# A change to a kernel

A Trainium2 kernel in Tile for eight cores. Each change is traced through the code before it is run; then its result is given, and at the end why.

## The inputs

From the reference program:

~~~python
D_MODEL = 1024
BATCH = 1
SEQ = 2048
DEPTH = 1
N_MEM = 256
RMS_EPS = 1e-6
RG_HEADS = 8
RG_HEAD_DIM = 64
RG_W = RG_HEADS * RG_HEAD_DIM
CONV_WIDTH = 4
LRU_C = 8.0
DA_HEADS = 4
DA_HEAD_DIM = 64
DA_V_DIM = 2 * DA_HEAD_DIM
DA_W = DA_HEADS * DA_V_DIM
LAYER_INDEX = 1
LAMBDA_INIT = 0.8 - 0.6 * math.exp(-0.3 * (LAYER_INDEX - 1))
Q_BLOCK = 128
XA_HEADS = 4
XA_HEAD_DIM = 128
XA_W = XA_HEADS * XA_HEAD_DIM
D_MIX = RG_W + DA_W + XA_W
IN_SPLITS = [RG_W, RG_W,
             DA_HEADS * 2 * DA_HEAD_DIM, DA_HEADS * 2 * DA_HEAD_DIM,
             DA_W, DA_W,
             XA_W, XA_W]
D_IN = sum(IN_SPLITS)
kernel_name = "hymba_style_rglru_diffattn_memxattn_layer"
_first_inputs = setup_float32
_narrow_inputs = setup_float32
~~~

The reference program's inputs, by name, type and shape, before any split over the cores:

~~~text
x: bfloat16 [1, 2048, 1024]
mem: bfloat16 [1, 256, 1024]
g_pre: bfloat16 [1024]
g_mem: bfloat16 [1024]
w_in: bfloat16 [1024, 4096]
w_mem_kv: bfloat16 [1024, 1024]
conv_w: bfloat16 [4, 512]
conv_b: bfloat16 [512]
w_rg_a: bfloat16 [8, 64, 64]
b_rg_a: bfloat16 [512]
w_rg_x: bfloat16 [8, 64, 64]
b_rg_x: bfloat16 [512]
lru_lambda: bfloat16 [512]
lambda_q1: bfloat16 [64]
lambda_k1: bfloat16 [64]
lambda_q2: bfloat16 [64]
lambda_k2: bfloat16 [64]
g_subln: bfloat16 [128]
w_out: bfloat16 [1536, 1024]
g_post: bfloat16 [1024]
~~~

## The kernel

This version passes the check below.

~~~python
import math
import ml_dtypes
import numpy as np
from concourse import bass, mybir
from concourse.replica_groups import get_cc_xor_peer_info
F32 = mybir.dt.float32
BF = mybir.dt.bfloat16
I32 = mybir.dt.int32
AF = mybir.ActivationFunctionType
OP = mybir.AluOpType
AX = mybir.AxisListType
ET = mybir.EngineType
POOL = ET.Pool
LAMBDA_INIT = 0.8 - 0.6 * math.exp(-0.3 * 0)
EPS = 1e-6
RGX, RGG, DQ, DK, DV, DG, XQ, XG = range(8)
SAFE_PROD = (8.0 * 60.0) ** 2
NEG = -1e30
def input_shard_spec():
    return {}
def kernel(tc, ins, outs):
    from contextlib import ExitStack
    nc = tc.nc
    out = outs[0]
    x, mem = ins["x"], ins["mem"]
    sp, act, dve, pe, pool = nc.sync, nc.scalar, nc.vector, nc.tensor, nc.gpsimd
    pid = nc.partition_id()
    h = pid // 2
    j = pid % 2
    ident_np = np.eye(128, dtype=np.float32)
    tri_np = np.triu(np.ones((128, 128), dtype=np.float32))
    neg_np = (1.0 - np.tril(np.ones((128, 128), dtype=np.float32))) * NEG
    cbf = nc.inline_tensor(np.concatenate([ident_np, tri_np, neg_np], axis=1).astype(ml_dtypes.bfloat16), name="cbf_tab")
    jt = np.zeros((8, 128, 4), dtype=np.float32)
    for r in range(8):
        jt[r, :, 0] = r % 2
        jt[r, :, 1] = 1 - r % 2
        jt[r, :, 2] = (1 - r % 2) * NEG
    jtab = nc.inline_tensor(jt, name="j_tab")
    with ExitStack() as es:
        big = es.enter_context(tc.sbuf_pool(name="big", bufs=1))
        wk = es.enter_context(tc.sbuf_pool(name="wk", bufs=2))
        def T(shape, dt, name):
            return big.tile(shape, dt, name=name)
        k_par = [T([128, 1024], BF, f"k_par{m}") for m in range(2)]
        v_par = T([128, 8, 130], BF, "v_par")
        tail_par = T([128, 8, 4], BF, "tail_par")
        carr = T([128, 2, 20], F32, "carr")
        yRA = T([128, 2, 4, 2, 128], BF, "yRA")
        yRD = [T([128, 4, 128], BF, f"yRD{c}") for c in range(2)]
        G = [T([128, 8, 1024], BF, f"G{c}") for c in range(2)]
        consts = T([128, 384], BF, "consts")
        ident, tri, negm = consts[:, 0:128], consts[:, 128:256], consts[:, 256:384]
        jv = T([128, 4], F32, "jv")
        w = T([128, 8, 8, 128], BF, "w")
        wkv = T([128, 8, 2, 128], BF, "wkv")
        wo = T([128, 12, 1024], BF, "wo")
        prow_g = T([16, 128], BF, "prow_g")
        prow = T([16, 128], BF, "prow")
        lamr = T([128, 4, 64], BF, "lamr")
        wga = T([128, 128], BF, "wga")
        wgx = T([128, 128], BF, "wgx")
        gpost = T([128, 1024], BF, "gpost")
        xres = T([128, 2, 1024], BF, "xres")
        early_cm = tc.sbuf_pool(name="early", bufs=1)
        early = early_cm.__enter__()
        xn = early.tile([128, 8, 1024], BF, name="xn")
        memn = T([128, 2, 1024], BF, "memn")
        xv = x[0].rearrange("(i j p) d -> p j i d", j=2, p=128)
        wv = ins["w_in"].rearrange("(k p) (g h f) -> p k h g f", p=128, g=8, h=4)
        def load_x(q):
            sp.dma_start(out=xn[:, 2 * q : 2 * q + 2, :], in_=xv[:, bass.ds(j, 1), 2 * q : 2 * q + 2, :].rearrange("p a i d -> p (a i) d"))
        def load_w(g):
            sp.dma_start(out=w[:, :, g, :], in_=wv[:, :, bass.ds(h, 1), g, :].rearrange("p k a f -> p k (a f)"))
        act.dma_start(out=consts[:], in_=cbf[:, :])
        act.dma_start(out=prow_g[0:8, :], in_=ins["g_pre"].rearrange("(k p) -> k p", p=128))
        act.dma_start(out=prow_g[8:16, :], in_=ins["g_mem"].rearrange("(k p) -> k p", p=128))
        wkvv = ins["w_mem_kv"].rearrange("(k p) (g h f) -> p k h g f", p=128, g=2, h=4)
        load_x(0)
        load_x(1)
        load_x(2)
        load_w(RGX)
        load_x(3)
        for g in (DK, DV, DQ):
            load_w(g)
        sp.dma_start(out=memn[:], in_=mem[0].rearrange("(b p) d -> p b d", p=128))
        for g in range(2):
            sp.dma_start(out=wkv[:, :, g, :], in_=wkvv[:, :, bass.ds(h, 1), g, :].rearrange("p k a f -> p k (a f)"))
        for g in (XQ, RGG, DG, XG):
            load_w(g)
        wov = ins["w_out"].rearrange("(k p) d -> p k d", p=128)
        xr = x[0].rearrange("(c h j p) d -> p c h j d", c=2, h=4, j=2)
        def load_wo(k):
            pool.memset(wo[0:1, k, 0:1], 0.0)
            sp.dma_start(out=wo[:, k : k + 2, :], in_=wov[:, k : k + 2, :])
        def load_post():
            pool.memset(gpost[0:1, 0:1], 0.0)
            sp.dma_start(out=gpost[:], in_=ins["g_post"].rearrange("(a f) -> a f", a=1).broadcast_to([128, 1024]))
            for c in range(2):
                sp.dma_start(out=xres[:, c, :], in_=xr[:, c, bass.ds(h, 1), bass.ds(j, 1), :].rearrange("p a b d -> p (a b d)"))
        pool.dma_start(out=jv[:], in_=jtab[bass.ds(pid, 1), :, :].rearrange("a p f -> (a p) f"))
        pool.memset(prow[:], 0.0)
        pool.dma_start(out=prow[0:4, :], in_=ins["conv_w"][:, bass.ds(h * 128, 128)])
        for n, nm in enumerate(["conv_b", "b_rg_a", "b_rg_x", "lru_lambda"]):
            pool.dma_start(out=prow[4 + n : 5 + n, :], in_=ins[nm].rearrange("(a f) -> a f", a=1)[:, bass.ds(h * 128, 128)])
        pool.dma_start(out=prow[8:9, :], in_=ins["g_subln"].rearrange("(a f) -> a f", a=1))
        pool.memset(wga[:], 0.0)
        pool.memset(wgx[:], 0.0)
        for t, nm in ((wga, "w_rg_a"), (wgx, "w_rg_x")):
            for e in range(2):
                pool.dma_start(out=t[64 * e : 64 * e + 64, 64 * e : 64 * e + 64], in_=ins[nm][bass.ds(h * 2 + e, 1), :, :].rearrange("a p f -> (a p) f"))
        for n, nm in enumerate(["lambda_q1", "lambda_k1", "lambda_q2", "lambda_k2"]):
            pool.dma_start(out=lamr[:, n, :], in_=ins[nm].rearrange("(a f) -> a f", a=1).broadcast_to([128, 64]))
        eps_c = T([128, 1], F32, "eps_c")
        dve.memset(eps_c[:], EPS)
        c16 = T([128, 1], F32, "c16")
        dve.memset(c16[:], 0.0625)
        ind = T([128, 4], BF, "ind")
        dve.memset(ind[:], 0.0)
        dve.memset(ind[0:64, 0:1], 1.0)
        dve.memset(ind[64:128, 1:2], 1.0)
        dve.memset(ind[:, 2:3], 0.5 ** 0.5)
        ones3 = T([3, 1], BF, "ones3")
        dve.memset(ones3[:], 1.0)
        psS = es.enter_context(tc.psum_pool(name="psS", bufs=4))
        psO = es.enter_context(tc.psum_pool(name="psO", bufs=1))
        def stile(dt=F32, n=512):
            return psS.tile([128, n], dt, name="s_ps", tag="s")
        hnT = T([128, 8, 1024], BF, "hnT")
        memT = T([128, 8, 256], BF, "memT")
        k_own = [T([128, 1024], BF, f"k_own{m}") for m in range(2)]
        v_own = T([128, 8, 130], BF, "v_own")
        tail_own = T([128, 8, 4], BF, "tail_own")
        qz = [T([128, 1024], BF, f"qz{m}") for m in range(2)]
        xqT = T([128, 1024], BF, "xqT")
        kmT = T([128, 256], BF, "kmT")
        vm = T([128, 2, 130], BF, "vm")
        sg = {g: T([128, 1024], BF, f"sg{g}") for g in (RGG, DG, XG)}
        rgx = T([128, 8, 132], BF, "rgx")
        yA = T([128, 2, 4, 2, 128], BF, "yA")
        yD = [T([128, 4, 128], BF, f"yD{c}") for c in range(2)]
        pool.memset(v_own[:, :, 128:130], 1.0)
        pool.memset(vm[:, :, 128:130], 1.0)
        for m in range(2):
            oh = slice(64 - 64 * m, 128 - 64 * m)
            for t in (k_own[m], k_par[m]):
                pool.memset(t[oh, :], 0.0)
                pool.memset(t[64 - 64 * m : 65 - 64 * m, :], 1.0)
        ss = T([128, 16], F32, "ss")
        rst = T([128, 16], F32, "rst")
        pG = T([128, 16], F32, "pG")
        gpre, gmem = pG[:, 0:8], pG[:, 8:16]
        def blk(t, b0, n, f=128):
            return t.rearrange("p (b f) -> p b f", f=f)[:, b0 : b0 + n, :]
        def rsqrt_mean(o, s, n):
            act.activation(o, s, AF.Ln, scale=1.0 / n, bias=eps_c[:])
            act.activation(o, o, AF.Exp, scale=-0.5)
        def norm_stats(src, blks, base, late=False):
            hb = []
            for n, b in enumerate(blks):
                sq = wk.tile([128, 1024], BF, name="sqk", tag="sqk")
                col = ss[:, base + b : base + b + 1]
                if n % 2:
                    dve.scalar_tensor_tensor(sq[:], src[:, b, :], 1.0, src[:, b, :], OP.mult, OP.mult, accum_out=col)
                else:
                    act.activation(sq[:], src[:, b, :], AF.Square, accum_out=col)
                if n % 2:
                    rsqrt_mean(rst[:, base + b - 1 : base + b + 1], ss[:, base + b - 1 : base + b + 1], 1024)
                    for bb in (b - 1, b):
                        t = src[:, bb, :] if late else early.tile([128, 1024], BF, name="hn", tag="hn", bufs=4)
                        dve.tensor_scalar(t if late else t[:], src[:, bb, :], rst[:, base + bb : base + bb + 1], None, OP.mult)
                        hb.append(t)
            return hb
        def norm_tr(hb, dstT, g, col0):
            W = len(hb) * 128
            for dk in range(8):
                ps = stile(BF, 1024)
                for b, t in enumerate(hb):
                    pe.transpose(ps[:, b * 128 : b * 128 + 128], t[:, dk * 128 : dk * 128 + 128], ident)
                o = dstT[:, dk, col0 : col0 + W]
                if dk % 2:
                    act.activation(o, ps[:, 0:W], AF.Copy, scale=g[:, dk : dk + 1])
                else:
                    dve.tensor_scalar(o, ps[:, 0:W], g[:, dk : dk + 1], None, OP.mult)
        def projT(g, hf):
            ps = stile()
            for dk in range(8):
                pe.matmul(ps[:], w[:, dk, g, :], hnT[:, dk, hf * 512 : hf * 512 + 512], start=dk == 0, stop=dk == 7)
            return ps
        def gate_half(g, hf):
            ps = projT(g, hf)
            th = wk.tile([128, 512], BF, name="th", tag="th")
            act.activation(th[:], ps[:], AF.Tanh, scale=0.5)
            dve.scalar_tensor_tensor(sg[g][:, hf * 512 : hf * 512 + 512], th[:], 1.0, ps[:], OP.add, OP.mult)
        def gate(g):
            for hf in range(2):
                gate_half(g, hf)
        def proj_k(hf):
            cs = slice(hf * 512, hf * 512 + 512)
            ps = projT(DK, hf)
            act.copy(k_own[0][0:64, cs], ps[0:64, :])
            dve.tensor_copy(k_own[1][64:128, cs], ps[64:128, :])
        def proj_v(hf):
            ps = stile()
            for b in range(4):
                for dk in range(8):
                    pe.matmul(ps[:, b * 128 : b * 128 + 128], hnT[:, dk, (4 * hf + b) * 128 : (4 * hf + b) * 128 + 128], w[:, dk, DV, :], start=dk == 0, stop=dk == 7)
            dve.tensor_copy(v_own[:, 4 * hf : 4 * hf + 4, 0:128], blk(ps[:], 0, 4))
        def proj_x(hf):
            ps = projT(RGX, hf)
            act.copy(rgx[:, 4 * hf : 4 * hf + 4, 4:132], blk(ps[:], 0, 4))
            act.copy(tail_own[:, 4 * hf : 4 * hf + 4, :], blk(ps[:], 0, 4)[:, :, 124:128])
        es.enter_context(tc.manual_schedule())
        act.preload_act_table_set("natural_log_exp_and_others")
        pps = stile(BF, 1024)
        pe.transpose(pps[:, 0:16], prow_g[:], ident[0:16, 0:16])
        dve.tensor_copy(pG[:], pps[:, 0:16])
        hb = norm_stats(xn, (0, 1, 2, 3), 0)
        norm_tr(hb, hnT, gpre, 0)
        hb = norm_stats(xn, (4, 5, 6, 7), 0)
        proj_x(0)
        proj_k(0)
        norm_tr(hb, hnT, gpre, 512)
        early_cm.__exit__(None, None, None)
        rgp = es.enter_context(tc.sbuf_pool(name="rgp", bufs=1, reuse_waits="tile"))
        def R(shape, dt, name):
            return rgp.tile(shape, dt, name=name)
        proj_x(1)
        with tc.collective(
            replica_groups=[list(range(8))],
            shared_outs=[k_par[0][:], k_par[1][:], v_par[:], tail_par[:], carr[:], yRA[:], yRD[0][:], yRD[1][:], G[0][:], G[1][:]],
            sems=8,
        ) as cc:
            s_t, s_kv, s_c, s_a, s_y0, s_y1, s_g0, s_g1 = cc.sems
            s_y, s_g = (s_y0, s_y1), (s_g0, s_g1)
            def arms():
                for arm in tc.SwitchCoreId([POOL], n=256):
                    def peer(x, arm=arm):
                        p = get_cc_xor_peer_info(arm.logical, x, node_id_4=arm.node_id_4)
                        return p, bin(p.peer_dma_mask).count("1")
                    yield arm, arm.logical % 8, peer
            def send(p, dst, src, sem):
                cc.remote_dma(dst, src, remote_sem=sem, pid=p.peer_pid, routing_id=p.peer_routing_id, dma_engine_mask=p.peer_dma_mask)
            for arm, me, peer in arms():
                p, n = peer(1)
                send(p, tail_par[:], tail_own[:], s_t)
                cc.wait_inc(s_t, n, acquire=[tail_par[:]])
            for m in range(2):
                pool.memset(qz[m][64 - 64 * m : 128 - 64 * m, :], 0.0)
            proj_k(1)
            pT = T([128, 16], F32, "pT")
            pps = stile(BF, 1024)
            pe.transpose(pps[:, 0:16], prow[:], ident[0:16, 0:16])
            dve.tensor_copy(pT[:], pps[:, 0:16])
            cw = pT[:, 0:4]
            cb, ba, bx, lrl, gsub = (pT[:, 4 + n : 5 + n] for n in range(5))
            drv = T([128, 8], F32, "drv")
            ba2, bx2, m4sp, m512sp, gs4, lamn, m8sp = (drv[:, n : n + 1] for n in range(7))
            dve.tensor_scalar(ba2, ba, 0.5, None, OP.mult)
            dve.tensor_scalar(bx2, bx, 0.5, None, OP.mult)
            tps = T([128, 9, 4], BF, "tps")
            dve.memset(tps[:, 0, :], 0.0)
            dve.tensor_copy(tps[:, 1:9, :], tail_par[:])
            hal = T([128, 8, 4], F32, "hal")
            dve.tensor_scalar(hal[:], tps[:, 0:8, :], jv[:, 1:2], None, OP.mult)
            dve.scalar_tensor_tensor(rgx[:, :, 0:4], tps[:, 1:9, :], jv[:, 0:1], hal[:], OP.mult, OP.add)
            xc = R([128, 8, 128], F32, "xc")
            xcb = R([128, 1024], BF, "xcb")
            dve.tensor_scalar(xc[:], rgx[:, :, 4:132], cw[:, 3:4], cb, OP.mult, OP.add)
            for k in (2, 1, 0):
                o = xc[:] if k else blk(xcb[:], 0, 8)
                dve.scalar_tensor_tensor(o, rgx[:, :, 1 + k : 129 + k], cw[:, k : k + 1], xc[:], OP.mult, OP.add)
            proj_v(0)
            proj_v(1)
            for arm, me, peer in arms():
                p, n = peer(1)
                for m in range(2):
                    hr = slice(64 * m, 64 * m + 64)
                    send(p, k_par[m][hr, :], k_own[m][hr, :], s_kv)
                send(p, v_par[:], v_own[:], s_kv)
            bq = T([128, 8], F32, "bq")
            nk = T([128, 8], F32, "nk")
            def norms2(pair, col):
                sk = wk.tile([128, 1024], BF, name="sqk", tag="sqk")
                for m in range(2):
                    hr = slice(64 * m, 64 * m + 64)
                    pool.tensor_mul(sk[hr, :], pair[m][hr, :], pair[m][hr, :])
                def mm():
                    ps = stile()
                    for b in range(8):
                        pe.matmul(ps[:, 2 * b : 2 * b + 2], sk[:, b * 128 : b * 128 + 128], ind[:, 0:2], start=True, stop=True)
                    dve.tensor_reduce(col, ps[:, 0:16].rearrange("p (b m) -> p m b", m=2), AX.X, OP.max)
                return mm
            def norms1(src, n, col):
                sk = wk.tile([128, 1024], BF, name="sqk", tag="sqk")
                pool.tensor_mul(sk[:, 0 : 128 * n], src, src)
                def mm():
                    ps = stile()
                    for b in range(n):
                        pe.matmul(ps[:, b : b + 1], sk[:, b * 128 : b * 128 + 128], ind[:, 2:3], start=True, stop=True)
                    dve.tensor_reduce(col, ps[:, 0:n], AX.X, OP.max)
                return mm
            cown = T([128, 20], F32, "cown")
            dve.memset(cown[:, 18:20], 0.0)
            mm_k = norms2(k_own, cown[:, 16:18])
            load_wo(0)
            hb = norm_stats(memn, (0, 1), 8, True)
            sp1 = T([128, 4], F32, "sp1")
            dve.tensor_scalar(sp1[:, 2:3], lrl, -1.0, 0.0, OP.mult, OP.max)
            dve.scalar_tensor_tensor(sp1[:, 0:1], sp1[:, 2:3], 2.0, lrl, OP.mult, OP.add)
            act.activation(sp1[:, 1:2], sp1[:, 0:1], AF.Exp, scale=-1.0)
            act.activation(sp1[:, 1:2], sp1[:, 1:2], AF.Ln, bias=1.0)
            dve.tensor_add(sp1[:, 3:4], sp1[:, 1:2], sp1[:, 2:3])
            dve.tensor_scalar(m4sp, sp1[:, 3:4], -4.0, None, OP.mult)
            dve.tensor_scalar(m8sp, sp1[:, 3:4], -8.0, None, OP.mult)
            dve.tensor_scalar(m512sp, sp1[:, 3:4], -512.0, None, OP.mult)
            dve.tensor_scalar(gs4, gsub, 0.5 * (1.0 - LAMBDA_INIT), None, OP.mult)
            lp = T([128, 2, 64], F32, "lp")
            ls = T([128, 2], F32, "ls")
            for n in range(2):
                dve.tensor_mul(lp[:, n, :], lamr[:, 2 * n, :], lamr[:, 2 * n + 1, :])
            dve.tensor_reduce(ls[:], lp[:], AX.X, OP.add)
            act.activation(ls[:], ls[:], AF.Exp)
            dve.tensor_sub(lamn, ls[:, 1:2], ls[:, 0:1])
            dve.tensor_scalar(lamn, lamn, -LAMBDA_INIT, None, OP.add)
            for hf in range(2):
                ps = projT(DQ, hf)
                act.copy(qz[0][0:64, hf * 512 : hf * 512 + 512], ps[0:64, :])
                dve.tensor_copy(qz[1][64:128, hf * 512 : hf * 512 + 512], ps[64:128, :])
            mm_q = norms2(qz, bq[:, 0:2])
            load_wo(2)
            def rg_gate(wg, b2, th):
                for hf in range(2):
                    ps = stile()
                    pe.matmul(ps[:], wg[:], xcb[:, hf * 512 : hf * 512 + 512], start=True, stop=True)
                    act.activation(th[:, hf * 512 : hf * 512 + 512], ps[:], AF.Tanh, scale=0.5, bias=b2)
            thr = R([128, 1024], F32, "thr")
            thi = R([128, 1024], BF, "thi")
            a = R([128, 8, 128], F32, "a")
            a2 = R([128, 1024], F32, "a2")
            u = R([128, 8, 128], F32, "u")
            hs = R([128, 1024], F32, "hs")
            af, uf = a[:].rearrange("p b f -> p (b f)"), u[:].rearrange("p b f -> p (b f)")
            rg_gate(wga, ba2, thr)
            rg_gate(wgx, bx2, thi)
            act.activation(a2[:], thr[:], AF.Exp, scale=m8sp, bias=m8sp)
            act.preload_act_table_set("natural_log_exp_and_others")
            dve.tensor_scalar(a2[:], a2[:], 1.0 - 2.0 ** -24, None, OP.min)
            act.activation(a2[:], a2[:], AF.Ln, scale=-0.0625, bias=c16[:])
            act.activation(a2[:], a2[:], AF.Exp, scale=0.5)
            act.activation(af, thr[:], AF.Exp, scale=m4sp, bias=m4sp)
            dve.tensor_reduce(cown[:, 0:8], blk(thr[:], 0, 8), AX.X, OP.add)
            act.activation(cown[:, 0:8], cown[:, 0:8], AF.Exp, scale=m4sp, bias=m512sp)
            mm_k()
            norm_tr(hb, memT, gmem, 0)
            dve.scalar_tensor_tensor(uf, thi[:], 1.0, xcb[:], OP.add, OP.mult)
            dve.tensor_mul(uf, uf, a2[:])
            a0 = T([128, 8, 1], F32, "a0")
            dve.tensor_copy(a0[:], a[:, :, 0:1])
            dve.memset(a[:, :, 0:1], 0.0)
            dve.tensor_tensor_scan(hs[:], af, uf, 0.0, OP.mult, OP.add)
            dve.tensor_copy(cown[:, 8:16], blk(hs[:], 0, 8)[:, :, 127])
            for hf in range(2):
                ps = projT(XQ, hf)
                act.copy(xqT[:, hf * 512 : hf * 512 + 512], ps[:])
            ps = stile()
            for dk in range(8):
                pe.matmul(ps[:, 0:256], wkv[:, dk, 0, :], memT[:, dk, :], start=dk == 0, stop=dk == 7)
            act.copy(kmT[:], ps[:, 0:256])
            ps = stile()
            for b in range(2):
                for dk in range(8):
                    pe.matmul(ps[:, b * 128 : b * 128 + 128], memT[:, dk, b * 128 : b * 128 + 128], wkv[:, dk, 1, :], start=dk == 0, stop=dk == 7)
            dve.tensor_copy(vm[:, :, 0:128], blk(ps[:], 0, 2))
            mm_q()
            for arm, me, peer in arms():
                tot = 0
                for xx in (0, 1):
                    p, n = peer(xx)
                    send(p, carr[:, me % 2, :], cown[:], s_c)
                    tot += n
                cc.wait_inc(s_kv, 3 * peer(1)[1], acquire=[k_par[0][:], k_par[1][:], v_par[:]])
                cc.wait_inc(s_c, tot, acquire=[carr[:]])
            mm_m = norms1(kmT[:], 2, nk[:, 2:3])
            mm_x = norms1(xqT[:], 8, bq[:, 2:3])
            for k in (8, 10, 4, 6):
                load_wo(k)
            load_post()
            def flag_check():
                dve.tensor_max(nk[:, 0:2], carr[:, 0, 16:18], carr[:, 1, 16:18])
                kqb = T([128, 2, 32], BF, "kqb")
                dve.memset(kqb[:], 0.0)
                dve.tensor_copy(kqb[:, 0, 0:3], nk[:, 0:3])
                dve.tensor_copy(kqb[:, 1, 0:3], bq[:, 0:3])
                tp = stile(BF, 1024)
                for n in range(2):
                    pe.transpose(tp[0:32, n * 128 : n * 128 + 128], kqb[:, n, :], ident)
                kx = T([3, 4], F32, "kx")
                dve.tensor_reduce(kx[:, 0:2], tp[0:3, 0:256].rearrange("p (n f) -> p n f", f=128), AX.X, OP.max)
                dve.tensor_mul(kx[:, 2:3], kx[:, 0:1], kx[:, 1:2])
                kok = T([3, 1], BF, "kok")
                dve.tensor_scalar(kok[:], kx[:, 2:3], SAFE_PROD, None, OP.is_lt)
                ps = stile()
                pe.matmul(ps[0:1, 0:1], ones3[:], kok[:], start=True, stop=True)
                flag = T([1, 1], I32, "flag")
                dve.tensor_copy(flag[:], ps[0:1, 0:1])
                return flag
            def rg_finish():
                cseq = T([128, 2, 8, 2], F32, "cseq")
                for k in range(2):
                    dve.tensor_copy(cseq[:, k, :, :], carr[:, :, 8 * k : 8 * k + 8].rearrange("p j b -> p b j"))
                cst = T([128, 18], F32, "cst")
                dve.memset(cst[:, 0:1], 0.0)
                dve.tensor_tensor_scan(cst[:, 1:17], cseq[:, 0, :, :].rearrange("p b j -> p (b j)"), cseq[:, 1, :, :].rearrange("p b j -> p (b j)"), 0.0, OP.mult, OP.add)
                cin = T([128, 8, 1], F32, "cin")
                cs2 = cst[:].rearrange("p (b j) -> p b j", j=2)
                dve.tensor_scalar(cin[:], cs2[:, 0:8, 0:1], jv[:, 1:2], None, OP.mult)
                dve.scalar_tensor_tensor(cin[:], cs2[:, 0:8, 1:2], jv[:, 0:1], cin[:], OP.mult, OP.add)
                dve.tensor_mul(cin[:], cin[:], a0[:])
                dve.tensor_add(u[:, :, 0:1], u[:, :, 0:1], cin[:])
                dve.tensor_tensor_scan(hs[:], af, uf, 0.0, OP.mult, OP.add)
                for c in range(2):
                    dve.tensor_mul(yA[:, c, :, 0, :], blk(hs[:], 4 * c, 4), blk(sg[RGG][:], 4 * c, 4))
            XS = 128.0 ** -0.5
            def xattn_parts(c, safe=False):
                P = [wk.tile([128, 512], BF, name="P1", tag="P1", bufs=5) for m in range(2)]
                ox = wk.tile([128, 4, 128], BF, name="ox", tag="ox")
                def probs():
                    for m in range(2):
                        ps = stile()
                        pe.matmul(ps[:], kmT[:, m * 128 : m * 128 + 128], xqT[:, c * 512 : c * 512 + 512], start=True, stop=True)
                        act.activation(P[m][:], ps[:], AF.Exp, scale=XS)
                def probs_safe():
                    for q in range(4):
                        ps = stile()
                        pe.matmul(ps[:, 0:256], xqT[:, c * 512 + q * 128 : c * 512 + q * 128 + 128], kmT[:], start=True, stop=True)
                        mx = wk.tile([128, 1], F32, name="mx", tag="mx")
                        dve.tensor_reduce(mx[:], ps[:, 0:256], AX.X, OP.max)
                        dve.tensor_scalar(mx[:], mx[:], -XS, None, OP.mult)
                        pq = wk.tile([128, 256], BF, name="pq", tag="pq")
                        act.activation(pq[:], ps[:, 0:256], AF.Exp, scale=XS, bias=mx[:])
                        pt = stile(BF, 1024)
                        for m in range(2):
                            pe.transpose(pt[:, m * 128 : m * 128 + 128], pq[:, m * 128 : m * 128 + 128], ident)
                        for m in range(2):
                            dve.tensor_copy(P[m][:, q * 128 : q * 128 + 128], pt[:, m * 128 : m * 128 + 128])
                def weighted():
                    for qq in range(2):
                        o = stile()
                        for q in range(2):
                            for m in range(2):
                                pe.matmul(o[:, q * 129 : q * 129 + 129], P[m][:, (2 * qq + q) * 128 : (2 * qq + q) * 128 + 128], vm[:, m, 0:129], start=m == 0, stop=m == 1)
                        rx = wk.tile([128, 2], F32, name="rx", tag="rx")
                        dve.reciprocal(rx[:], o[:, 0:258].rearrange("p (q f) -> p q f", f=129)[:, :, 128])
                        for q in range(2):
                            dve.tensor_scalar(ox[:, 2 * qq + q, :], o[:, q * 129 : q * 129 + 128], rx[:, q : q + 1], None, OP.mult)
                def gated():
                    tp = stile(BF, 1024)
                    for q in range(4):
                        pe.transpose(tp[:, q * 128 : q * 128 + 128], ox[:, q, :], ident)
                    dve.scalar_tensor_tensor(yA[:, c, :, 1, :], blk(tp[:], 0, 4), 0.5, blk(sg[XG][:], 4 * c, 4), OP.mult, OP.mult)
                return (probs_safe if safe else probs), weighted, gated
            gate(RGG)
            mm_m()
            mm_x()
            fin0 = xattn_parts(0)
            fin0[0]()
            gate_half(XG, 0)
            fin0[1]()
            gate_half(XG, 1)
            fin0[2]()
            fin1 = xattn_parts(1)
            fin1[0]()
            rg_finish()
            gate_half(DG, 0)
            fin1[1]()
            flag = flag_check()
            gate_half(DG, 1)
            fin1[2]()
            act.preload_act_table_set("natural_log_exp_and_others")
            fv = nc.values_load(flag[:], engines=[ET.PE, ET.Activation, ET.DVE, ET.SP], min_val=0, max_val=3)
            with tc.If(fv < 3):
                for c in range(2):
                    for f in xattn_parts(c, True):
                        f()
                mcol = T([128, 32], BF, "mcol")
                dve.memset(mcol[:], 0.0)
                for m in range(2):
                    for b in range(8):
                        mx4 = wk.tile([128, 8], F32, name="mx4", tag="mx4")
                        dve.memset(mx4[:], NEG)
                        for s, kk in ((0, k_own[m]), (1, k_par[m])):
                            for g0 in range(0, b + 1, 4):
                                nb = min(4, b + 1 - g0)
                                ps = stile()
                                pe.matmul(ps[:, 0 : nb * 128], qz[m][:, b * 128 : b * 128 + 128], kk[:, g0 * 128 : (g0 + nb) * 128], start=True, stop=True)
                                full = nb if g0 + nb <= b else nb - 1
                                slot = 4 * s + 2 * (g0 // 4)
                                if full:
                                    dve.tensor_reduce(mx4[:, slot : slot + 1], ps[:, 0 : full * 128], AX.X, OP.max)
                                if full < nb:
                                    dg = wk.tile([128, 128], F32, name="dg", tag="dg")
                                    pd = ps[:, full * 128 : full * 128 + 128]
                                    if s == 0:
                                        dve.tensor_add(dg[:], pd, negm)
                                    else:
                                        dve.tensor_scalar(dg[:], pd, jv[:, 2:3], None, OP.add)
                                    dve.tensor_reduce(mx4[:, slot + 1 : slot + 2], dg[:], AX.X, OP.max)
                        mm = wk.tile([128, 1], F32, name="mm", tag="mm")
                        dve.tensor_reduce(mm[:], mx4[:], AX.X, OP.max)
                        dve.tensor_scalar(mcol[:, 8 * m + b : 8 * m + b + 1], mm[:], -1.0, None, OP.mult)
                tp = stile(BF, 1024)
                pe.transpose(tp[0:32, 0:128], mcol[:], ident)
                mrow = T([32, 128], BF, "mrow")
                dve.tensor_copy(mrow[:], tp[0:32, 0:128])
                for m in range(2):
                    for b in range(8):
                        sp.dma_start(out=qz[m][64 - 64 * m : 65 - 64 * m, b * 128 : b * 128 + 128], in_=mrow[8 * m + b : 8 * m + b + 1, :])
            def finalize(c, q, O):
                r = wk.tile([128, 2], F32, name="r", tag="r")
                t = wk.tile([128, 128], F32, name="t", tag="t")
                o = wk.tile([128, 128], F32, name="o", tag="o")
                osq = wk.tile([128, 128], F32, name="osq", tag="osq")
                s1 = wk.tile([128, 2], F32, name="s1", tag="s1")
                ob = wk.tile([128, 128], BF, name="ob", tag="ob")
                def combine():
                    dve.reciprocal(r[:], O[:, 0:258].rearrange("p (q f) -> p q f", f=129)[:, :, 128])
                    dve.tensor_scalar(r[:, 1:2], r[:, 1:2], lamn, None, OP.mult)
                    dve.tensor_scalar(t[:], O[:, 0:128], r[:, 0:1], None, OP.mult)
                    dve.scalar_tensor_tensor(o[:], O[:, 129:257], r[:, 1:2], t[:], OP.mult, OP.add)
                    dve.scalar_tensor_tensor(osq[:], o[:], 1.0, o[:], OP.mult, OP.mult, accum_out=s1[:, 0:1])
                def norm():
                    rsqrt_mean(s1[:, 1:2], s1[:, 0:1], 128)
                    dve.tensor_scalar(ob[:], o[:], s1[:, 1:2], None, OP.mult)
                def gated():
                    tp = stile(BF, 1024)
                    pe.transpose(tp[:, 0:128], ob[:], ident)
                    dve.scalar_tensor_tensor(yD[c][:, q, :], tp[:, 0:128], gs4, sg[DG][:, (4 * c + q) * 128 : (4 * c + q) * 128 + 128], OP.mult, OP.mult)
                return combine, norm, gated
            def scores(c, O, i, s, m):
                off = max(i - 4 * c, 0) * 128
                kk = k_own if s == 0 else k_par
                P = wk.tile([128, 512], BF, name="P1", tag="P1", bufs=5)
                S = stile()
                pe.matmul(S[:, off:512], kk[m][:, i * 128 : i * 128 + 128], qz[m][:, c * 512 + off : c * 512 + 512], start=True, stop=True)
                act.activation(P[:, off:], S[:, off:], AF.Exp, scale=0.125)
                if i >= 4 * c:
                    d = P[:, off : off + 128]
                    if s == 0:
                        dve.tensor_mul(d, d, tri)
                    else:
                        dve.tensor_scalar(d, d, jv[:, 0:1], None, OP.mult)
                return P
            def values(c, O, i, s, m, P):
                v = v_own if s == 0 else v_par
                for q in reversed(range(max(i - 4 * c, 0), 4)):
                    pe.matmul(O[q][:, m * 129 : m * 129 + 129], P[:, q * 128 : q * 128 + 128], v[:, i, 0:129], start=i == 0 and s == 0 and m == 0, stop=i == 4 * c + q and s == 1, skip_group_check=True)
            def dattn(c, after, extra=()):
                O = [psO.tile([128, 512], F32, name=f"o{q}", tag=f"o{q}") for q in range(4)]
                units = [(c, O, i, s, m) for i in range(4 * c + 4) for s in (0, 1) for m in (0, 1)]
                events = [(at, f) for at, f in extra]
                Ps = {}
                AHEAD = 3
                for n in range(len(units) + AHEAD):
                    if n < len(units):
                        Ps[n] = scores(*units[n])
                    for f in [f for at, f in events if at == n]:
                        f()
                    p = n - AHEAD
                    if p >= 0:
                        values(*units[p], Ps.pop(p))
                        _, _, i, s, m = units[p]
                        if s == 1 and m == 1 and i >= 4 * c:
                            q = i - 4 * c
                            cmb, nrm, gtd = finalize(c, q, O[q])
                            cmb()
                            events += [(n + 3, nrm), (n + 6, gtd)]
                            if q == 3:
                                events.append((n + 6, lambda: after(c)))
                return [f for at, f in sorted(((a, n_) for n_, (a, _) in enumerate(events)), key=lambda z: z) for f in [events[f][1]] if at >= len(units) + AHEAD]
            def exchange_A():
                for arm, me, peer in arms():
                    for c in (0, 1):
                        for hx in range(4):
                            p, n = peer(2 * hx)
                            send(p, yRA[:, c, me // 2, :, :], yA[:, c, (me // 2) ^ hx, :, :], s_a)
            def exchange(c):
                for arm, me, peer in arms():
                    tot = sum(peer(2 * hx)[1] for hx in range(4))
                    for hx in range(4):
                        p, n = peer(2 * hx)
                        send(p, yRD[c][:, me // 2, :], yD[c][:, (me // 2) ^ hx, :], s_y[c])
                    if c == 0:
                        cc.wait_inc(s_a, 2 * tot, acquire=[yRA[:]])
                    cc.wait_inc(s_y[c], tot, acquire=[yRD[c][:]])
            def outproj_A(c, hf, ps, types=(0, 1)):
                for t in types:
                    for hh in range(4):
                        pe.matmul(ps[:], yRA[:, c, hh, t, :], wo[:, 8 * t + hh, hf * 512 : hf * 512 + 512], start=t + hh == 0, stop=False)
            def outproj_D(c, hf, ps):
                for hh in range(4):
                    pe.matmul(ps[:], yRD[c][:, hh, :], wo[:, 4 + hh, hf * 512 : hf * 512 + 512], start=False, stop=hh == 3)
            ov = out[0].rearrange("(c r p) d -> p c r d", c=2, r=8)
            class Finish:
                def __init__(self, c):
                    self.c = c
                    self.sy = wk.tile([128, 4], F32, name="sy", tag="sy")
                    self.t1 = wk.tile([128, 1024], BF, name="t1", tag="t1", bufs=1)
                    self.ot = wk.tile([128, 1024], BF, name="ot", tag="ot", bufs=1)
                    self.y = [None, None]
                def square(self, hf, ps):
                    sq = wk.tile([128, 512], BF, name="sq", tag="sq")
                    act.activation(sq[:], ps[:], AF.Square, accum_out=self.sy[:, hf : hf + 1])
                    self.y[hf] = ps
                def spill(self, hf):
                    y = wk.tile([128, 512], F32, name="ysp", tag="ysp")
                    dve.tensor_copy(y[:], self.y[hf][:])
                    self.y[hf] = y
                def scale(self):
                    dve.tensor_add(self.sy[:, 2:3], self.sy[:, 0:1], self.sy[:, 1:2])
                    rsqrt_mean(self.sy[:, 3:4], self.sy[:, 2:3], 1024)
                def emit(self, hf):
                    c, t1, ot = self.c, self.t1, self.ot
                    cs = slice(hf * 512, hf * 512 + 512)
                    dve.scalar_tensor_tensor(t1[:, cs], self.y[hf][:], self.sy[:, 3:4], gpost[:, cs], OP.mult, OP.mult)
                    dve.tensor_add(ot[:, cs], t1[:, cs], xres[:, c, cs])
                def gather(self):
                    c = self.c
                    for arm, me, peer in arms():
                        p, n = peer(me)
                        send(p, G[c][:, me, :], self.ot[:], s_g[c])
                        if me == 0:
                            cc.wait_inc(s_g[c], sum(peer(xx)[1] for xx in range(8)), acquire=[G[c][:]])
                    sp.dma_start(out=ov[:, c, :, :], in_=G[c][:], cond=pid == 0)
            exchange_A()
            rest = dattn(0, exchange)
            f0 = Finish(0)
            cur = {}
            def burst(hf, part):
                if part == 0:
                    cur[hf] = stile()
                ps = cur[hf]
                if part < 2:
                    outproj_A(0, hf, ps, (part,))
                else:
                    outproj_D(0, hf, ps)
            extra = [(2 + 3 * n, f) for n, f in enumerate(rest)]
            B = 13
            for hf in range(2):
                for part in range(3):
                    extra.append((B + 5 * hf + part, lambda hf=hf, part=part: burst(hf, part)))
                extra.append((B + 5 * hf + 3, lambda hf=hf: f0.square(hf, cur[hf])))
                extra.append((B + 5 * hf + 3, lambda hf=hf: f0.spill(hf)))
            extra += [(B + 11, f0.scale), (B + 12, lambda: f0.emit(0)), (B + 13, lambda: f0.emit(1)), (B + 13, f0.gather)]
            rest = dattn(1, exchange, extra)
            pp = [stile() for hf in range(2)]
            rest.pop(0)()
            outproj_A(1, 0, pp[0])
            for f in rest:
                f()
            outproj_A(1, 1, pp[1])
            f1 = Finish(1)
            for hf in range(2):
                outproj_D(1, hf, pp[hf])
                f1.square(hf, pp[hf])
            f1.scale()
            f1.emit(0)
            f1.emit(1)
            f1.gather()
~~~

## The check

Each version is built for the chip and then run in the instruction-level simulator with its race detector on. The run must end, and the outputs must be finite and agree with the reference within bounds. A version can fail by a data race, a semaphore race, a deadlock, NaN or inf, wrong values, a read of memory that it has not written, or a refusal by the build. The simulator fills memory that was never written with NaN and refuses most reads of bytes that still belong to an earlier tile. Tile gives a tile its slot at its first write; tiles of one tag take their slots in the order in which the code first writes them, while other ready work may be reordered; a deadlock over slots is found when the kernel is built.

## Change 1, to the kernel above

~~~diff
--- before.py
+++ after.py
@@ -304,7 +304,24 @@
             dve.memset(cown[:, 18:20], 0.0)
             mm_k = norms2(k_own, cown[:, 16:18])
             load_wo(0)
-            hb = norm_stats(memn, (0, 1), 8, True)
+            for hf in range(2):
+                ps = projT(DQ, hf)
+                act.copy(qz[0][0:64, hf * 512 : hf * 512 + 512], ps[0:64, :])
+                dve.tensor_copy(qz[1][64:128, hf * 512 : hf * 512 + 512], ps[64:128, :])
+            mm_q = norms2(qz, bq[:, 0:2])
+            load_wo(2)
+            def rg_gate(wg, b2, th):
+                for hf in range(2):
+                    ps = stile()
+                    pe.matmul(ps[:], wg[:], xcb[:, hf * 512 : hf * 512 + 512], start=True, stop=True)
+                    act.activation(th[:, hf * 512 : hf * 512 + 512], ps[:], AF.Tanh, scale=0.5, bias=b2)
+            thr = R([128, 1024], F32, "thr")
+            thi = R([128, 1024], BF, "thi")
+            a = R([128, 8, 128], F32, "a")
+            a2 = R([128, 1024], F32, "a2")
+            u = R([128, 8, 128], F32, "u")
+            hs = R([128, 1024], F32, "hs")
+            af, uf = a[:].rearrange("p b f -> p (b f)"), u[:].rearrange("p b f -> p (b f)")
             sp1 = T([128, 4], F32, "sp1")
             dve.tensor_scalar(sp1[:, 2:3], lrl, -1.0, 0.0, OP.mult, OP.max)
             dve.scalar_tensor_tensor(sp1[:, 0:1], sp1[:, 2:3], 2.0, lrl, OP.mult, OP.add)
@@ -323,24 +340,6 @@
             act.activation(ls[:], ls[:], AF.Exp)
             dve.tensor_sub(lamn, ls[:, 1:2], ls[:, 0:1])
             dve.tensor_scalar(lamn, lamn, -LAMBDA_INIT, None, OP.add)
-            for hf in range(2):
-                ps = projT(DQ, hf)
-                act.copy(qz[0][0:64, hf * 512 : hf * 512 + 512], ps[0:64, :])
-                dve.tensor_copy(qz[1][64:128, hf * 512 : hf * 512 + 512], ps[64:128, :])
-            mm_q = norms2(qz, bq[:, 0:2])
-            load_wo(2)
-            def rg_gate(wg, b2, th):
-                for hf in range(2):
-                    ps = stile()
-                    pe.matmul(ps[:], wg[:], xcb[:, hf * 512 : hf * 512 + 512], start=True, stop=True)
-                    act.activation(th[:, hf * 512 : hf * 512 + 512], ps[:], AF.Tanh, scale=0.5, bias=b2)
-            thr = R([128, 1024], F32, "thr")
-            thi = R([128, 1024], BF, "thi")
-            a = R([128, 8, 128], F32, "a")
-            a2 = R([128, 1024], F32, "a2")
-            u = R([128, 8, 128], F32, "u")
-            hs = R([128, 1024], F32, "hs")
-            af, uf = a[:].rearrange("p b f -> p (b f)"), u[:].rearrange("p b f -> p (b f)")
             rg_gate(wga, ba2, thr)
             rg_gate(wgx, bx2, thi)
             act.activation(a2[:], thr[:], AF.Exp, scale=m8sp, bias=m8sp)
@@ -351,6 +350,10 @@
             act.activation(af, thr[:], AF.Exp, scale=m4sp, bias=m4sp)
             dve.tensor_reduce(cown[:, 0:8], blk(thr[:], 0, 8), AX.X, OP.add)
             act.activation(cown[:, 0:8], cown[:, 0:8], AF.Exp, scale=m4sp, bias=m512sp)
+            hb = norm_stats(memn, (0, 1), 8, True)
+            for hf in range(2):
+                ps = projT(XQ, hf)
+                act.copy(xqT[:, hf * 512 : hf * 512 + 512], ps[:])
             mm_k()
             norm_tr(hb, memT, gmem, 0)
             dve.scalar_tensor_tensor(uf, thi[:], 1.0, xcb[:], OP.add, OP.mult)
@@ -360,9 +363,6 @@
             dve.memset(a[:, :, 0:1], 0.0)
             dve.tensor_tensor_scan(hs[:], af, uf, 0.0, OP.mult, OP.add)
             dve.tensor_copy(cown[:, 8:16], blk(hs[:], 0, 8)[:, :, 127])
-            for hf in range(2):
-                ps = projT(XQ, hf)
-                act.copy(xqT[:, hf * 512 : hf * 512 + 512], ps[:])
             ps = stile()
             for dk in range(8):
                 pe.matmul(ps[:, 0:256], wkv[:, dk, 0, :], memT[:, dk, :], start=dk == 0, stop=dk == 7)
@@ -471,13 +471,10 @@
             fin0[2]()
             fin1 = xattn_parts(1)
             fin1[0]()
+            flag = flag_check()
+            fin1[1]()
             rg_finish()
-            gate_half(DG, 0)
-            fin1[1]()
-            flag = flag_check()
-            gate_half(DG, 1)
             fin1[2]()
-            act.preload_act_table_set("natural_log_exp_and_others")
             fv = nc.values_load(flag[:], engines=[ET.PE, ET.Activation, ET.DVE, ET.SP], min_val=0, max_val=3)
             with tc.If(fv < 3):
                 for c in range(2):
@@ -537,47 +534,61 @@
                     pe.transpose(tp[:, 0:128], ob[:], ident)
                     dve.scalar_tensor_tensor(yD[c][:, q, :], tp[:, 0:128], gs4, sg[DG][:, (4 * c + q) * 128 : (4 * c + q) * 128 + 128], OP.mult, OP.mult)
                 return combine, norm, gated
-            def scores(c, O, i, s, m):
+            def scores(c, O, i, s, ms):
                 off = max(i - 4 * c, 0) * 128
+                W, nm = 512 - off, len(ms)
                 kk = k_own if s == 0 else k_par
                 P = wk.tile([128, 512], BF, name="P1", tag="P1", bufs=5)
                 S = stile()
-                pe.matmul(S[:, off:512], kk[m][:, i * 128 : i * 128 + 128], qz[m][:, c * 512 + off : c * 512 + 512], start=True, stop=True)
-                act.activation(P[:, off:], S[:, off:], AF.Exp, scale=0.125)
+                for n, m in enumerate(ms):
+                    pe.matmul(S[:, n * W : n * W + W], kk[m][:, i * 128 : i * 128 + 128], qz[m][:, c * 512 + off : c * 512 + 512], start=True, stop=True)
+                act.activation(P[:, 0 : nm * W], S[:, 0 : nm * W], AF.Exp, scale=0.125)
                 if i >= 4 * c:
-                    d = P[:, off : off + 128]
+                    d = P[:, 0 : nm * W].rearrange("p (m w) -> p m w", m=nm)[:, :, 0:128]
                     if s == 0:
-                        dve.tensor_mul(d, d, tri)
+                        dve.tensor_mul(d, d, tri.unsqueeze(1).broadcast_to([128, nm, 128]))
                     else:
                         dve.tensor_scalar(d, d, jv[:, 0:1], None, OP.mult)
                 return P
-            def values(c, O, i, s, m, P):
+            def values(c, O, i, s, ms, P):
                 v = v_own if s == 0 else v_par
-                for q in reversed(range(max(i - 4 * c, 0), 4)):
-                    pe.matmul(O[q][:, m * 129 : m * 129 + 129], P[:, q * 128 : q * 128 + 128], v[:, i, 0:129], start=i == 0 and s == 0 and m == 0, stop=i == 4 * c + q and s == 1, skip_group_check=True)
-            def dattn(c, after, extra=()):
+                q0 = max(i - 4 * c, 0)
+                W = 512 - 128 * q0
+                for q in reversed(range(q0, 4)):
+                    for n, m in enumerate(ms):
+                        lo = n * W + (q - q0) * 128
+                        pe.matmul(O[q][:, m * 129 : m * 129 + 129], P[:, lo : lo + 128], v[:, i, 0:129], start=i == 0 and s == 0 and m == 0, stop=i == 4 * c + q and s == 1, skip_group_check=True)
+            def dattn(c, after, extra=(), lag=(3, 6)):
                 O = [psO.tile([128, 512], F32, name=f"o{q}", tag=f"o{q}") for q in range(4)]
-                units = [(c, O, i, s, m) for i in range(4 * c + 4) for s in (0, 1) for m in (0, 1)]
-                events = [(at, f) for at, f in extra]
+                units = []
+                for i in range(4 * c + 4):
+                    for s in (0, 1):
+                        for ms in ((0, 1),) if i >= 4 * c + 2 else ((0,), (1,)):
+                            units.append((c, O, i, s, ms))
+                events = [(at, n, f) for n, (at, f) in enumerate(extra)]
                 Ps = {}
                 AHEAD = 3
-                for n in range(len(units) + AHEAD):
+                total = len(units) + AHEAD
+                for n in range(total):
                     if n < len(units):
                         Ps[n] = scores(*units[n])
-                    for f in [f for at, f in events if at == n]:
+                    for _, _, f in sorted((e for e in events if e[0] == n), key=lambda e: e[1]):
                         f()
                     p = n - AHEAD
                     if p >= 0:
                         values(*units[p], Ps.pop(p))
-                        _, _, i, s, m = units[p]
-                        if s == 1 and m == 1 and i >= 4 * c:
+                        _, _, i, s, ms = units[p]
+                        if s == 1 and ms[-1] == 1 and i >= 4 * c:
                             q = i - 4 * c
                             cmb, nrm, gtd = finalize(c, q, O[q])
                             cmb()
-                            events += [(n + 3, nrm), (n + 6, gtd)]
+                            a, b = n + lag[0], n + lag[1]
+                            if n == total - 1:
+                                a, b = total, total + 1
+                            events += [(a, len(events), nrm), (b, len(events) + 1, gtd)]
                             if q == 3:
-                                events.append((n + 6, lambda: after(c)))
-                return [f for at, f in sorted(((a, n_) for n_, (a, _) in enumerate(events)), key=lambda z: z) for f in [events[f][1]] if at >= len(units) + AHEAD]
+                                events.append((b, len(events), lambda: after(c)))
+                return [f for at, _, f in sorted((e for e in events if e[0] >= total), key=lambda e: (e[0], e[1]))]
             def exchange_A():
                 for arm, me, peer in arms():
                     for c in (0, 1):
@@ -631,9 +642,10 @@
                         send(p, G[c][:, me, :], self.ot[:], s_g[c])
                         if me == 0:
                             cc.wait_inc(s_g[c], sum(peer(xx)[1] for xx in range(8)), acquire=[G[c][:]])
-                    sp.dma_start(out=ov[:, c, :, :], in_=G[c][:], cond=pid == 0)
+                    for r in range(0, 8, 2):
+                        sp.dma_start(out=ov[:, c, r : r + 2, :], in_=G[c][:, r : r + 2, :], cond=pid == 0)
             exchange_A()
-            rest = dattn(0, exchange)
+            rest = dattn(0, exchange, [(2, lambda: gate_half(DG, 0)), (5, lambda: gate_half(DG, 1)), (6, lambda: act.preload_act_table_set("natural_log_exp_and_others"))], (4, 7))
             f0 = Finish(0)
             cur = {}
             def burst(hf, part):
@@ -644,8 +656,8 @@
                     outproj_A(0, hf, ps, (part,))
                 else:
                     outproj_D(0, hf, ps)
-            extra = [(2 + 3 * n, f) for n, f in enumerate(rest)]
-            B = 13
+            extra = [(1 + n, f) for n, f in enumerate(rest)]
+            B = 11
             for hf in range(2):
                 for part in range(3):
                     extra.append((B + 5 * hf + part, lambda hf=hf, part=part: burst(hf, part)))
~~~

### Trace

1. Hunks, in order:
   - DQ projection, `norms2(qz...)`, `rg_gate` and the rgp tiles move above the `sp1`/lambda block; `norm_stats(memn...)` leaves that place (tag `sqk`, bufs=2).
   - `norm_stats(memn...)` and the XQ projection now stand before `mm_k()` (tags `sqk`, `s`).
   - `flag_check`, `fin1[1]`, `rg_finish` are reordered; the DG gates and a table preload leave.
   - `scores`/`values` take `ms`, packing both heads into one S bank and one P1 tile.
   - `dattn` gets new units, `lag`, event indices and a special rule for the last iteration.
   - `gather` stores G in four DMAs.
   - `dattn(0)` gets the DG gates as events and `lag` (4, 7); `rest` is replayed at `1 + n`, and `B` becomes 11.

2. `sqk`: `sk` of `k_own` and `sk` of `qz` are both live when the Square of `norm_stats(memn)` wants a slot. Can it ever get one? The first is freed by the matmuls of `mm_k`, which come later in the code. PE meets four `rg_gate` tiles, two XQ tiles, then `mm_k`. The gate tiles are freed by Tanh, which ACT issues before that Square, so XQ0, XQ1 and `mm_k` take three of the four `s` slots without any ACT copy queued behind it. `mm_k` reads only `sk` and `ind`. The Square then gets the slot, nothing reads its output afterwards, and the odd block's tile can take the same slot from the free pool. No cycle is shown.

3. Moved readers: `mm_q` is defined after both qz copies, and `load_wo(2)` needs nothing. `lamn`, `m4sp`, `m8sp` and `m512sp` are still written before the Exp that reads them. `memn` is scaled in place before `norm_tr`. `xqT` is written before `norms1` reads it. `rg_finish` writes `yA` t=0 before `exchange_A`. These close.

4. Packed scores, c=0: for i=2, off=256 and W=256, so two heads fill S[:, 0:512], one 2 KiB bank. For i=3, W=128 and 256 columns are used. Does the second `start=True` harm the first head? The Trainium skill's PSUM page says `first_mm` clears bits, not data, and neither half is accumulated onto afterwards, so the data stands. P offsets: i=3, q=3 gives lo=0 and 128, matching the two heads. For single heads W=512-off and lo=(q-q0)*128, again matching. The mask view `[128, nm, 128]` takes the first block of each head, the diagonal one. In `values`, O[q] starts once, at i=0, s=0, m=0, and m=1 finds clear bits at its own columns. This closes.

5. Units of `dattn(0)`. i=0 and i=1 give four units each, p=0..3 and p=4..7; i=2 gives p=8, 9; i=3 gives p=10, 11. There are 12 units, so `total = 15`, and n runs 0..14. `finalize` runs where s=1 and `ms[-1] == 1`, at n=p+3:
   - q=0: p=3, n=6; norm 10, gated 13.
   - q=1: p=7, n=10; norm 14, gated 17.
   - q=2: p=9, n=12; norm 16, gated 19.
   - q=3: p=11, n=14, which is `total - 1`, so `a, b = total, total + 1` gives norm 15, gated 16.

6. When does `after(0)` run? `events.append((b, len(events), lambda: after(c)))` uses q=3's b, so 16. Indices: three extras take 0..2, q=0 takes 3, 4, q=1 takes 5, 6, q=2 takes 7, 8, q=3 takes 9, 10, and `after` 11. The returned list holds events with at >= 15, sorted by (at, index):
   - 15: q=3 norm
   - 16: q=2 norm (7), q=3 gated (10), `after` (11)
   - 17: q=1 gated
   - 19: q=2 gated

   Does the caller restore the order? `extra = [(1 + n, f) for n, f in enumerate(rest)]` gives 1, 2, 3, 4, 5, 6, so `exchange(0)` is issued at n=4 of `dattn(1)`, while the q=1 and q=2 gated steps come at 5 and 6.

7. What does `exchange(0)` read? `send(p, yRD[c][:, me // 2, :], yD[c][:, (me // 2) ^ hx, :], s_y[c])` with hx 0..3 sends all four q rows of `yD[0]` on every core. The only writer is `gated`: `dve.scalar_tensor_tensor(yD[c][:, q, :], ...)`. At the send, q=0 (written at n=13 of `dattn(0)`) and q=3 are written, while q=1 and q=2 are not. Tile takes dependencies from the traced order, so the later writes are held behind the send as write-after-read; no edge makes the send wait for them. No memset of `yD` exists, and it lives in `big` for the whole kernel, so no older data stands there. The sends read never-written bytes, filled with NaN.

8. Was the older order safe? There q=3 always got the same lag as the others, so `after` at n+6 followed every gated step. The shortened lag for the last iteration is new, combined with merged units that finalize two iterations apart. For c=1 the lag is (3, 6): 16 units for i=0..3, 8 for i=4, 5, and 4 for i=6, 7, hence 28 units and total 31. q=1 finalizes at n=26 (gated 32), q=2 at 28 (gated 34), q=3 at 30 (gated 32). `after` is at 32 with a later index than q=1, but q=2 gated at 34 still follows it. The same fault returns in the second half for q=2.

9. Remaining places. `ob`, bufs=2: q=1 and q=3 are live when q=2's norm asks for a slot; PE's transpose of q=3 can still free one, since it does not depend on that DVE write. `gather` splits eight rows into four two-row stores after the same acquire. DG gates at n=2 and 5 precede the first `gated` at 13. These close.

10. The early exchange holds on every schedule, because the traced order itself puts it before the two writes. Receivers would take NaN into `yRD` and the D projection, but the first bad act is the send's read of `yD[0]` rows 1 and 2, never written. A report of NaN downstream is the other possible face. The forecast is a failure by unwritten memory.

Verdict before the run: it reads memory that it has not written, or goes out of bounds (chance of passing: 4 in 100).

### Result

The version read memory that it had not written, or went out of bounds.

~~~text
concourse.bass_interp.WorkerFailure: Worker process crashed during simulation: 4 (exit code 1)
Worker 4 raised RuntimeError: Attempt to read data for sbuf tensor yD0_203 (id: 50) accessed memory that's uninitialized
~~~

## Trying a fix

Steps 6 to 8 already found it: worker 4's uninitialized read of `yD0_203` is the send of `yD[0]` in `after(0)` at 16, before the gated steps at 17 and 19. The repair must put `after` behind every gated step in both halves, 34 included.

~~~diff
--- before.py
+++ after.py
@@ -588,5 +588,5 @@
                             events += [(a, len(events), nrm), (b, len(events) + 1, gtd)]
                             if q == 3:
-                                events.append((b, len(events), lambda: after(c)))
+                                events.append((max(e[0] for e in events), len(events), lambda: after(c)))
                 return [f for at, _, f in sorted((e for e in events if e[0] >= total), key=lambda e: (e[0], e[1]))]
             def exchange_A():
~~~

`after` moves to 19 in the first half and 34 in the second, with the last index, so it follows all four `gated` steps. `rest` still has six entries; `exchange(0)` falls at n=6 of `dattn(1)`, before the D burst at 13. No tile or count changes. The risk left is a fault that the early crash hid, for example in the packed scores or the split store. Chance of passing: 88 in 100.

The patched version passed the check.

The new due times, 19 and 34, follow from the code, and the pass agrees with them. The patched version was not run on a chip. The patch cures the fault: each exchange now follows all four writers of its rows, with no order beyond what the sends need. It gives up only the earlier places of the exchanges in the trace: `exchange(0)` moves from n=4 to n=6 of `dattn(1)`, and `exchange(1)` moves from due time 32 to 34, behind the gated step of q=2. The packed scores and the split store passed only together with the rest, so neither is proven alone.

## Why change 1 failed

The rule, from the code: Tile orders accesses as traced, so a later write cannot feed an earlier read. Before the change one lag served every q, so q=3, finalized last, had the latest gated step, and `after`, appended behind it, sorted last. On a chip (not run) the sends would carry stale SBUF bytes into the projection, so harm.

The trace in hindsight. The forecast was right. Steps 5 to 7 decided it, and their due times, replay places and sole writer of `yD` recount correctly, as do step 8's 28 units, total 31, and q=2 due at 34 against 32. That second fault is absent from the patched version, where `after` is due at 34 too, with a later index. One false detail: step 3 says `lamn` is "written before the Exp that reads them"; no Exp reads `lamn`, its reader is `dve.tensor_scalar(r[:, 1:2], r[:, 1:2], lamn, ...)` in `combine`, still later. The run reached simulation, so the build found no slot deadlock of the kind steps 2 and 9 asked about. No step rested on left-out lines.

To carry over. When the items of a hand-written event schedule can have different lags, the item that is finalized last need not be due last. List every due time and confirm the consumer still sorts after all producers, in each half.
